# A change to a kernel

A Trainium2 kernel in raw Bass. Each change is traced through the code before it is run; then its result is given, and at the end why.

## The inputs

From the reference program:

~~~python
D_MODEL = 1024
BATCH = 1
SEQ = 512
DEPTH = 1
DEC_BATCH = 1
DEC_SEQ = 1024
PAST_LEN = 128
HEAD_DIM = 64
H_A = 8
KV_A = 2
G_A = H_A // KV_A
H_B = 8
KV_B = 2
G_B = H_B // KV_B
D_A = H_A * HEAD_DIM
D_B = H_B * HEAD_DIM
D_MIX = D_A + D_B
IN_COLS = (H_A + 2 * KV_A + H_B + 2 * KV_B) * HEAD_DIM
WINDOW = 128
BLOCK = 128
KSPAN = BLOCK + 2 * WINDOW
NUM_BUCKETS = 32
MAX_DISTANCE = 128
GRID_W = 64
ROPE_THETA = 10000.0
AX_PAIRS = HEAD_DIM // 4
N_EXPERTS = 16
CAPACITY_FACTOR = 2
D_EXPERT = 512
D_PLE = 256
EPS = 1e-6
NEG = -1e30
kernel_name = "hymba_hybrid_encoder_ec_moe"
_drawn_inputs = setup_inputs
def setup_inputs(seed: int = 0) -> dict:
    key = jax.random.key(seed)
    ks = jax.random.split(key, 24)
    f = jnp.float32
    def nrm(k, shape, scale):
        return jax.random.normal(k, shape, f) * scale
    def gain(k, shape):
        return 1.0 + 0.02 * jax.random.normal(k, shape, f)
    return {
        "x_prompt": nrm(ks[0], (BATCH, SEQ, D_MODEL), 1.0),
        "x_sample": nrm(ks[1], (DEC_BATCH, DEC_SEQ, D_MODEL), 1.0),
        "p_prompt": nrm(ks[2], (DEPTH, BATCH, SEQ, D_PLE), 1.0),
        "p_sample": nrm(ks[3], (DEPTH, DEC_BATCH, DEC_SEQ, D_PLE), 1.0),
        "g_attn": gain(ks[4], (DEPTH, D_MODEL)),
        "w_in": nrm(ks[5], (DEPTH, D_MODEL, IN_COLS), D_MODEL ** -0.5),
        "sink_a": nrm(ks[6], (DEPTH, H_A), 0.5),
        "rel_bias": nrm(ks[7], (NUM_BUCKETS, H_A), 0.5),
        "gq_b": gain(ks[8], (DEPTH, HEAD_DIM)),
        "gk_b": gain(ks[9], (DEPTH, HEAD_DIM)),
        "g_out_a": gain(ks[10], (DEPTH, D_A)),
        "g_out_b": gain(ks[11], (DEPTH, D_B)),
        "w_out": nrm(ks[12], (DEPTH, D_MIX, D_MODEL), D_MIX ** -0.5),
        "g_ffn": gain(ks[13], (DEPTH, D_MODEL)),
        "w_router": nrm(ks[14], (DEPTH, D_MODEL, N_EXPERTS), D_MODEL ** -0.5),
        "w_gate": nrm(ks[15], (DEPTH, N_EXPERTS, D_MODEL, D_EXPERT), D_MODEL ** -0.5),
        "w_up": nrm(ks[16], (DEPTH, N_EXPERTS, D_MODEL, D_EXPERT), D_MODEL ** -0.5),
        "w_down": nrm(ks[17], (DEPTH, N_EXPERTS, D_EXPERT, D_MODEL), D_EXPERT ** -0.5),
        "g_ple": gain(ks[18], (DEPTH, D_MODEL)),
        "w_ple_gate": nrm(ks[19], (DEPTH, D_MODEL, D_MODEL), D_MODEL ** -0.5),
        "w_ple_proj": nrm(ks[20], (DEPTH, D_PLE, D_MODEL), D_PLE ** -0.5),
        "g_final": gain(ks[21], (D_MODEL,)),
    }
def setup_inputs(seed=0):
    import zlib
    import numpy as np
    out = dict(_drawn_inputs(seed))
    spreads = {}
    factors = {'sink_a': 8.0,
     'gq_b': 4.538,
     'gk_b': 4.208,
     'g_out_a': 4.457,
     'g_out_b': 4.335,
     'g_ffn': 4.518,
     'g_ple': 8.0,
     'g_final': 2.746}
    for name, (base, spread) in spreads.items():
        noise = np.random.default_rng([zlib.crc32(name.encode()), seed]).standard_normal(out[name].shape)
        drawn = base * np.exp(spread * noise) if base else spread * noise
        out[name] = __import__('jax').numpy.asarray(drawn.astype(out[name].dtype))
    for name, factor in factors.items():
        out[name] = (out[name] * factor).astype(out[name].dtype)
    return out
~~~

## The kernel

This version passes the check below. Parts that the changes do not touch are left out, as marked.

~~~python
from contextlib import ExitStack
import numpy as np
import concourse.bass as bass
from concourse import mybir
F32 = mybir.dt.float32
F32R = mybir.dt.float32r
U32 = mybir.dt.uint32
ALU = mybir.AluOpType
ACT = mybir.ActivationFunctionType
AX = mybir.AxisListType
P = 128
T_SAMPLE, T_PROMPT = 1024, 512
TOKENS = T_SAMPLE + T_PROMPT
TILES = TOKENS // P
SAMPLE_TILES = T_SAMPLE // P
D = 1024
KC = D // P
HD = 64
# ... lines 19 to 21 left out
QKV = 2 * (HEADS + 2 * KV) * HD
QK_B = (HEADS + KV) * HD
BANK = 512
SCALE = HD ** -0.5
BUCKETS = 32
SPAN = 3 * P
REL = 4 * P
NEG = -1e30
EXPERTS = 16
D_EXPERT = 512
D_PLE = 256
EPS = 1e-6
GRID_W = 64
# ... lines 35 to 37 left out
        self.nc, self.ctx, self.stage = nc, ctx, stage
        self.held = []
        ctx.callback(self.give_back)
    def sb(self, name, shape, dt=F32):
        return self.ctx.enter_context(self.nc.sbuf_tensor(f"{self.stage}_{name}", shape, dt))
    def ps(self, name, shape, dt=F32):
        return self.ctx.enter_context(self.nc.psum_tensor(f"{self.stage}_{name}", shape, dt))
    def sem(self, name):
        self.held.append(self.nc.alloc_semaphore(f"{self.stage}_{name}"))
        return self.held[-1]
# ... lines 48 to 50 left out
    def sems(self, name, n):
        return [self.sem(f"{name}{i}") for i in range(n)]
def make_identity(pool, ident, cleared, ready):
    pool.memset(ident[:], 0.0).then_inc(cleared, 1)
    pool.wait_ge(cleared, 1)
    pool.affine_select(out=ident[:], in_=ident[:], compare_op=ALU.not_equal, fill=1.0, base=0,
                       pattern=[[-1, P]], channel_multiplier=1).then_inc(ready, 1)
def over_tiles(engine, tile, n, ahead=0, lag=0):
# ... lines 59 to 66 left out
        sb, sem, sems = a.sb, a.sem, a.sems
# ... lines 68 to 70 left out
        ident = sb("ident", [P, P])
# ... lines 72 to 99 left out
        p_out = a.ps("p_out", [P, QKV])
        p_qk = a.ps("p_qk", [P, 2, 4, P])
        w_landed = sems("w_landed", 2)
        g_landed, cleared, ident_ready, consts = sem("g_landed"), sem("cleared"), sem("ident_ready"), sem("consts")
# ... lines 104 to 106 left out
        xT_made, h_hi_made, h_lo_made, mm_done = sem("xT_made"), sem("h_hi_made"), sem("h_lo_made"), sem("mm_done")
        act_step, dve_step, pool_step = sem("act_step"), sem("dve_step"), sem("pool_step")
        qk_round, qk_copied = sem("qk_round"), sem("qk_copied")
        sp_turn = sem("sp_turn")
        q_stored, k_stored, v_stored = sem("q_stored"), sem("k_stored"), sems("v_stored", 2)
        block = ctx.enter_context(nc.Block())
# ... lines 113 to 142 left out
            def load(t, s):
                row = sp.snap(t * P)
                sp.wait_ge(squared, t - 1)
                sp.wait_ge(normed, t - 1)
                sp.sem_inc(sp_turn, 1)
                sp.dma_start(x_sb[:, s, :], x[bass.ds(row, P), :]).then_inc(x_landed[s], 16)
# ... lines 149 to 196 left out
            def high(t, s, first):
                act.wait_ge(xT_made, t + 1)
                if not first:
                    act.wait_ge(mm_done, (t - 1) * 3)
                act.activation(h_hi[:, s, :, :], p_xT[:], ACT.Copy).then_inc(h_hi_made, 1)
# ... lines 202 to 266 left out
            def low(t, s):
                dve.wait_ge(h_hi_made, t + 1)
                dve.tensor_tensor(h_lo[:, s, :, :], p_xT[:], h_hi[:, s, :, :].bitcast(F32),
                                  ALU.subtract).then_inc(h_lo_made, 1)
# ... lines 271 to 399 left out
        out_sb, rows = a.sb("outside", [HEADS, REL]), a.sb("rows", [HEADS, REL])
        p_rows = a.ps("p_rows", [HEADS, REL])
        landed, looked, added, stored = a.sem("landed"), a.sem("looked"), a.sem("added"), a.sem("stored")
        block = ctx.enter_context(nc.Block())
# ... lines 404 to 413 left out
        def _(pe):
            pe.wait_ge(landed, 48)
            pe.matmul(p_rows[:], table[:], hot_sb[:], start=True, stop=True).then_inc(looked, 1)
        @block.vector
        def _(dve):
            dve.wait_ge(looked, 1)
            dve.tensor_tensor(rows[:], p_rows[:], out_sb[:], ALU.add).then_inc(added, 1)
def attend(nc, stage, tile0, n, qT_d, kT_d, v_d, rel_d, sink, g_mix, mixed_d):
# ... lines 422 to 424 left out
    with ExitStack() as ctx:
        a = Arena(nc, ctx, stage)
        sb, sem, sems = a.sb, a.sem, a.sems
        ident = sb("ident", [P, P])
        bias = sb("bias", [P, HEADS, SPAN])
# ... lines 430 to 442 left out
        ntop = sb("ntop", [P, 2, 2 * HEADS])
        total = sb("total", [P, 2, 2 * HEADS])
# ... lines 445 to 457 left out
        cleared, ident_ready, halves = sem("cleared"), sem("ident_ready"), sem("halves")
# ... lines 459 to 466 left out
        sp_turn, dve_turn = sem("sp_turn"), sem("dve_turn")
        A, B = 0, 1
# ... lines 469 to 478 left out
        block = ctx.enter_context(nc.Block())
# ... lines 480 to 489 left out
        def run(engine, tile):
            tile(0, 0, True, False)
            with engine.Fori(0, (n - 2) // 2) as m:
                tile(m * 2 + 1, 1, False, False)
                tile(m * 2 + 2, 0, False, False)
            tile(n - 1, 1, False, True)
# ... lines 496 to 515 left out
            def store(i, g):
                row = tok + i * P if isinstance(i, int) else sp.snap(i * P + tok)
                sp.wait_ge(mixed_made[g], i + 1)
                sp.sem_inc(sp_turn, 1)
                rows = slice(row, row + P) if isinstance(i, int) else bass.ds(row, P)
                sp.dma_start(mixed_d[rows, g * BANK:(g + 1) * BANK], mixed[g][:]).then_inc(stored[g], 16)
# ... lines 522 to 530 left out
            def step(i, s, last=False):
                load(i + 1, 1 - s, False, last)
                store(i - 1, A)
                store(i - 1, B)
# ... lines 535 to 740 left out
            def rows(i, g):
                dve.wait_ge(o_turned[g], i + 1)
                dve.wait_ge(share_made[g], i + 1)
                dve.tensor_tensor(o[g][:].rearrange("p (k g) d -> p g k d", k=KV),
                                  p_ot[:].rearrange("p g (k d) -> p g k d", k=KV),
                                  share[g][:].rearrange("p (k g) -> p g k", k=KV).unsqueeze(3)
                                  .broadcast_to([P, GROUP, KV, HD]), ALU.mult).then_inc(o_made[g], 1)
# ... lines 748 to 805 left out
class Weights:
    def __init__(self, a, name, chunks, cols, ring):
        self.chunks, self.cols, self.ring = chunks, cols, ring
        self.raw = a.sb(f"{name}_raw", [P, ring, cols])
        self.hi = a.sb(f"{name}_hi", [P, chunks, cols], F32R)
        self.lo = a.sb(f"{name}_lo", [P, chunks, cols], F32R)
        self.landed = a.sems(f"{name}_landed", ring)
        self.hi_made, self.lo_made = a.sem(f"{name}_hi_made"), a.sem(f"{name}_lo_made")
    def load(self, sp, w):
        for k in range(self.chunks):
            if k >= self.ring:
                sp.wait_ge(self.lo_made, k - self.ring + 1)
            sp.dma_start(self.raw[:, k % self.ring, :], w[k * P:(k + 1) * P, :]).then_inc(
                self.landed[k % self.ring], 16)
    def high(self, act, k):
        act.wait_ge(self.landed[k % self.ring], 16 * (k // self.ring + 1))
        act.activation(self.hi[:, k, :], self.raw[:, k % self.ring, :], ACT.Copy).then_inc(self.hi_made, 1)
    def low(self, dve, k):
# ... lines 824 to 830 stand in the diff
        w = Weights(a, "w", KC, D, 2)
        w_r = sb("w_r", [P, KC, EXPERTS])
        ident = sb("ident", [P, P])
        g_all = sb("g_all", [P, D])
        nhalf, eps = sb("nhalf", [P, 1]), sb("eps", [P, 1])
        m_sb, x_sb = sb("m", [P, 2, D]), sb("x", [P, 2, D])
        m_hi, m_lo = sb("m_hi", [P, 2, KC, P], F32R), sb("m_lo", [P, 2, KC, P], F32R)
        x1, h_sb = sb("x1", [P, 2, D]), sb("h", [P, 2, D])
        sq = sb("sq", [P, D], mybir.dt.bfloat16)
# ... lines 840 to 849 stand in the diff
         logits_made, ntop_made, exp_made, share_made, aff_made, affT_made, affT_out) = (sem(n) for n in (
# ... lines 851 to 868 stand in the diff
            return not isinstance(t, int) or t >= n
        def before(t, s):
            return (t - s) * 8
        @block.sync
        def _(sp):
            def rows(t):
                return slice(t * P, (t + 1) * P) if isinstance(t, int) else bass.ds(sp.snap(t * P), P)
            def load(t, s):
                at = rows(t)
# ... lines 878 to 880 left out
                sp.dma_start(m_sb[:, s, :], mixed_d[at, :]).then_inc(m_landed[s], 16)
                if later(t, 2):
                    sp.wait_ge(x1_made, t - 1)
                    sp.sem_inc(sp_turn, 1)
                sp.dma_start(x_sb[:, s, :], x[at, :]).then_inc(x_landed[s], 16)
            def store(t, s):
                at = rows(t)
                sp.wait_ge(x1_made, t + 1)
                sp.sem_inc(sp_turn, 1)
                sp.dma_start(acc_d[at, :], x1[:, s, :]).then_inc(x1_stored[s], 16)
# ... lines 891 to 924 stand in the diff
            pool.memset(nhalf[:], -0.5).then_inc(consts, 1)
            pool.memset(eps[:], EPS).then_inc(consts, 1)
            pool.wait_ge(consts, 2)
            def root(t, s):
                pool.wait_ge(squared, t + 1)
# ... lines 930 to 938 stand in the diff
                act.wait_ge(mT_made, t + 1)
                if later(t, 2):
                    act.wait_ge(mm_done, (t - 1) * 2)
                act.activation(m_hi[:, s, :, :], p_mT[:], ACT.Copy).then_inc(m_hi_made, 1)
            def square(t, s):
                act.wait_ge(x1_made, t + 1)
                if later(t, 1):
                    act.wait_ge(squared, t)
                act.activation(sq[:], x1[:, s, :], ACT.Square, scale=D ** -0.5, accum_out=ss[:, s, :]).then_inc(
                    squared, 1)
            def copy_hT(t):
                act.wait_ge(hT_made, t + 1)
                if later(t, 1):
                    act.wait_ge(logits_made, t)
# ... lines 953 to 976 stand in the diff
                dve.wait_ge(m_hi_made, t + 1)
                dve.tensor_tensor(m_lo[:, s, :, :], p_mT[:], m_hi[:, s, :, :].bitcast(F32),
                                  ALU.subtract).then_inc(m_lo_made, 1)
            def add_x(t, s):
                dve.wait_ge(mm_done, t * 2 + 2)
                dve.wait_ge(x_landed[s], before(t, s) + 16)
                if later(t, 2):
                    dve.wait_ge(x1_stored[s], before(t, s))
                dve.tensor_tensor(x1[:, s, :], p_out[:], x_sb[:, s, :], ALU.add).then_inc(x1_made, 1)
            def norm(t, s):
                dve.wait_ge(rooted, t + 1)
                if later(t, 2):
                    dve.wait_ge(h_stored[s], before(t, s))
                dve.scalar_tensor_tensor(out=h_sb[:, s, :], in0=x1[:, s, :], scalar=rinv[:, s, :], in1=g_all[:],
# ... lines 991 to 997 stand in the diff
                dve.wait_ge(share_made, t + 1)
                if later(t, 1):
                    dve.wait_ge(affT_made, t)
# ... lines 1001 to 1014 stand in the diff
                    top(t - 2)
                if inside(t - 1):
                    norm(t - 1, 1 - s)
                if inside(t - 2):
                    affinity(t - 2)
            for k in range(KC):
# ... lines 1021 to 1028 stand in the diff
                pe.wait_ge(m_landed[s], before(t, s) + 16)
                if later(t, 1):
                    pe.wait_ge(m_lo_made, t)
                for k in range(KC):
                    mm = pe.transpose(p_mT[:, k, :], m_sb[:, s, k * P:(k + 1) * P], ident[:])
                mm.then_inc(mT_made, 1)
            def product(t, s, c):
# ... lines 1036 to 1039 left out
                cols = slice(c * BANK, (c + 1) * BANK)
                for k in range(KC):
                    if isinstance(t, int) and t == 0 and c == 0:
                        pe.wait_ge(w.lo_made, k + 1)
                    for n, (m, ww) in enumerate(((m_hi, w.hi), (m_hi, w.lo), (m_lo, w.hi))):
                        mm = pe.matmul(p_out[:, cols], m[:, s, k, :], ww[:, k, cols],
                                       start=(k == 0 and n == 0), stop=(k == KC - 1 and n == 2))
                mm.then_inc(mm_done, 1)
            def turn_h(t, s):
                pe.wait_ge(h_made, t + 1)
                if later(t, 1):
                    pe.wait_ge(hT_out, t)
                for k in range(KC):
                    mm = pe.transpose(p_hT[:, k, :], h_sb[:, s, k * P:(k + 1) * P], ident[:])
                mm.then_inc(hT_made, 1)
            def logits(t):
                pe.wait_ge(hT_out, t + 1)
# ... lines 1057 to 1070 stand in the diff
                if inside(t):
                    turn_m(t, s)
                if inside(t - 3):
                    turn_aff(t - 3)
                if inside(t - 2):
                    turn_h(t - 2, s)
                if inside(t - 1):
# ... lines 1078 to 1245 stand in the diff
    FC = D_EXPERT // P
    UNIT = FC * BANK
    RAW, SPLIT, PER = 6, 3, 6
    UNITS = PER * E
    X_ROUNDS, H_ROUNDS = 3, 2
    ROUNDS = X_ROUNDS + H_ROUNDS
    with ExitStack() as ctx:
        a = Arena(nc, ctx, "moe")
        sb, sem, sems = a.sb, a.sem, a.sems
        ident = sb("ident", [P, P])
# ... lines 1256 to 1262 left out
        ys, yr = sb("ys", [S, D]), sb("yr", [R, D])
# ... lines 1264 to 1266 left out
        cleared, ident_ready = sem("cleared"), sem("ident_ready")
        sp_turn, pe_turn = sem("sp_turn"), sem("pe_turn")
        raw_landed = sems("raw_landed", RAW)
        hi_made, lo_made = sem("hi_made"), sem("lo_made")
        unit_done, pair_done = sem("unit_done"), sem("pair_done")
        xs_landed, xr_landed = sem("xs_landed"), sem("xr_landed")
# ... lines 1273 to 1276 left out
        ys_added, yr_added = sem("ys_added"), sem("yr_added")
        block = ctx.enter_context(nc.Block())
# ... lines 1279 to 1290 left out
        def inside(e):
            return not is_int(e) or 0 <= e < E
        def later(e, n):
            return not is_int(e) or e >= n
# ... lines 1295 to 1308 left out
        def _(sp):
            def step(e):
                for j, n, at in units(e):
                    if j < 4:
                        w, row = (w_gate if j % 2 == 0 else w_up), e
                    else:
                        w, row = w_down, e - 1
# ... lines 1316 to 1328 left out
        @block.gpsimd
        def _(pool):
            make_identity(pool, ident, cleared, ident_ready)
            def gather(e):
                if e:
                    pool.wait_ge(t_done, x_round(e - 1) + X_ROUNDS)
# ... lines 1335 to 1343 stand in the diff
                    pool.indirect_dma_start(out=acc_d, out_offset=bass.IndirectOffsetOnAxis(
                        ap=slots[0:rows, col:col + 1], axis=0), in_=y[:], in_offset=None,
                        compute_op=ALU.add).then_inc(added, 16)
            for e in range(3):
                gather(e)
            for e in range(E):
# ... lines 1350 to 1352 left out
            pool.wait_ge(ys_added, 16 * E)
# ... lines 1354 to 1362 left out
        def _(act):
            def split(e, t):
                n, at = to_split(e, t)
# ... lines 1366 to 1409 left out
        def _(dve):
            def split(e, t):
                n, at = to_split(e, t)
                if at is None:
                    return
                dve.wait_ge(hi_made, n + 1)
                dve.tensor_tensor(w_lo[:, at % SPLIT], raw[:, at % RAW], w_hi[:, at % SPLIT].bitcast(F32),
                                  ALU.subtract).then_inc(lo_made, 1)
# ... lines 1418 to 1428 left out
            def multiply_prompt(e):
                dve.wait_ge(silu_made, e * 2 + 2)
                dve.tensor_tensor(hid_r[:], p_gu[R:2 * R, :], silu_r[R:2 * R, :], ALU.mult).then_inc(mul_made, 1)
            def hidden_low(e):
                dve.wait_ge(h_hi_made, e + 1)
                dve.tensor_tensor(hT_lo[:], p_t[:, 0, :].rearrange("p (f c) -> p f c", c=S), hT_hi[:].bitcast(F32),
                                  ALU.subtract).then_inc(t_out, 1)
                dve.wait_ge(t_done, h_round(e) + 2)
                dve.tensor_copy(hT_r[:], p_t[:, 1, 0:FC * R].rearrange("p (f c) -> p f c", c=R)).then_inc(t_out, 1)
            def weigh(e, q):
                if q < 2:
                    dve.wait_ge(unit_done, down_done(e) + q)
# ... lines 1441 to 1447 stand in the diff
                gate = gates[rows, col + e:col + e + 1] if is_int(e) else gates[rows, bass.ds(e + col, 1)]
                dve.tensor_scalar(y[:, q % 2 * BANK:(q % 2 + 1) * BANK], src, gate, None, ALU.mult).then_inc(weighed, 1)
            def step(e):
                if inside(e):
                    for t in (3, 4, 5):
                        split(e, t)
# ... lines 1454 to 1474 left out
        def _(pe):
# ... lines 1476 to 1548 left out
def embed_out(nc, acc_d, ple_d, w_pg, g_ple, g_final, y):
    with ExitStack() as ctx:
        a = Arena(nc, ctx, "tail")
        sb, sem, sems = a.sb, a.sem, a.sems
        w = Weights(a, "w", KC, D, 2)
        ident = sb("ident", [P, P])
# ... lines 1555 to 1562 left out
        p_T, p_out = a.ps("p_T", [P, KC, P]), a.ps("p_out", [P, 2, D])
        cleared, ident_ready, consts, g_landed = sem("cleared"), sem("ident_ready"), sem("consts"), sem("g_landed")
        x_landed, e_landed, sp_turn = sems("x_landed", 3), sems("e_landed", 2), sem("sp_turn")
        IN, OUT = 0, 1
        squared, meaned, rooted = sems("squared", 2), sems("meaned", 2), sems("rooted", 2)
        normed, T_made, hi_made, lo_made, mm_done, gated, scaled, x3_made, y_made = (
            sem(n) for n in ("normed", "T_made", "hi_made", "lo_made", "mm_done", "gated", "scaled", "x3_made",
                             "y_made"))
        y_stored = sems("y_stored", 2)
        block = ctx.enter_context(nc.Block())
        N = TILES
        ROUND = 6
        def later(t, n):
            return not isinstance(t, int) or t >= n
# ... lines 1577 to 1585 left out
        def inside(t):
            return not isinstance(t, int) or 0 <= t < N
# ... lines 1588 to 1597 left out
            def store(t):
                sp.wait_ge(y_made, t + 1)
                sp.dma_start(y[t * P:(t + 1) * P, :], y_sb[:, t % 2, :]).then_inc(y_stored[t % 2], 16)
# ... lines 1601 to 1642 left out
            def high(t):
                s = t % 2
                act.wait_ge(T_made, t + 1)
                if t >= 2:
                    act.wait_ge(mm_done, 2 * (t - 1))
                act.activation(h_hi[:, s], p_T[:], ACT.Copy).then_inc(hi_made, 1)
# ... lines 1649 to 1684 left out
            def low(t):
                s = t % 2
                dve.wait_ge(hi_made, t + 1)
                dve.tensor_tensor(h_lo[:, s], p_T[:], h_hi[:, s].bitcast(F32), ALU.subtract).then_inc(lo_made, 1)
# ... lines 1689 to 1718 left out
        def _(pe):
# ... lines 1720 to 1727 left out
            def product(t, c):
# ... lines 1729 to 1733 left out
                cols = slice(c * BANK, (c + 1) * BANK)
                for k in range(KC):
                    if t == 0 and c == 0:
                        pe.wait_ge(w.lo_made, k + 1)
                    for n, (h, ww) in enumerate(((h_hi, w.hi), (h_hi, w.lo), (h_lo, w.hi))):
                        mm = pe.matmul(p_out[:, s, cols], h[:, s, k, :], ww[:, k, cols],
# ... lines 1740 to 1748 left out
def encoder_layer(nc, i, y):
    def scratch(name, shape):
        return nc.dram_tensor(name, shape, F32).ap()
    qT_d = scratch("qT_d", (TOKENS, 2 * HEADS * P))
    kT_d = scratch("kT_d", (P, 4 * KV, TOKENS))
    v_d = scratch("v_d", (TOKENS, 2 * KV * HD))
    rel_d = scratch("rel_d", (P, HEADS, REL + P))
# ... lines 1756 to 1772 stand in the diff
    rel = np.arange(-(2 * P - 1), 2 * P + 1)
    half = BUCKETS // 2
    exact = half // 2
    n = np.abs(rel)
    ratio = np.log(np.maximum(n, 1).astype(np.float32) / np.float32(exact)) / np.float32(np.log(P / exact))
    large = np.minimum(exact + (ratio * np.float32(half - exact)).astype(np.int32), half - 1)
# ... lines 1779 to 1783 left out
def rope_rows():
    pos = np.arange(T_SAMPLE)
    freqs = np.float32(ROPE_THETA) ** (-np.arange(HD // 4, dtype=np.float32) / np.float32(HD // 4))
    row, col = (pos // GRID_W).astype(np.float32), (pos % GRID_W).astype(np.float32)
# ... lines 1788 to 1790 left out
    rows = np.concatenate([cos, sin], axis=1).astype(np.float32)
    return np.concatenate([rows, rows[:T_PROMPT]])
def kernel(**inputs):
# ... lines 1794 to 1798 left out
    at = np.cumsum([0, a_q, a_kv, a_kv, a_q, a_kv, a_kv])
# ... lines 1800 to 1820 left out
~~~

## The check

Each version is built for the chip and then run in the instruction-level simulator with its race detector on. The run must end, and the outputs must be finite and agree with the reference within bounds. A version can fail by a data race, a semaphore race, a deadlock, NaN or inf, wrong values, a read of memory that it has not written, or a refusal by the build. The simulator fills memory that was never written with NaN and refuses most reads of bytes that still belong to an earlier tile.

## Change 1, to the kernel above

~~~diff
--- before.py
+++ after.py
@@ -824,7 +824,10 @@
         dve.wait_ge(self.hi_made, k + 1)
         dve.tensor_tensor(self.lo[:, k, :], self.raw[:, k % self.ring, :], self.hi[:, k, :].bitcast(F32),
                           ALU.subtract).then_inc(self.lo_made, 1)
-def mix_out(nc, x, mixed_d, w_out, g_ffn, w_router, acc_d, h_d, aff_d):
+def mix_and_route(nc, x, mixed_d, w_out, g_ffn, w_router, p, w_pp, acc_d, h_d, ple_d, gates, slots):
+    CAP = [2 * T_SAMPLE // EXPERTS, 2 * T_PROMPT // EXPERTS]
+    COLS = [slice(0, T_SAMPLE), slice(T_SAMPLE, TOKENS)]
+    PC = D_PLE // P
     with ExitStack() as ctx:
         a = Arena(nc, ctx, "mix")
         sb, sem, sems = a.sb, a.sem, a.sems
@@ -840,10 +843,20 @@
         ss, mean, rinv = sb("ss", [P, 2, 1]), sb("mean", [P, 2, 1]), sb("rinv", [P, 2, 1])
         hT = sb("hT", [P, KC, P])
         ntop, e_r, total, share = sb("ntop", [P, 1]), sb("e_r", [P, EXPERTS]), sb("total", [P, 1]), sb("share", [P, 1])
-        aff, affT = sb("aff", [P, EXPERTS]), sb("affT", [EXPERTS, 2, P])
-        p_mT, p_hT = a.ps("p_mT", [P, KC, P]), a.ps("p_hT", [P, KC, P])
-        p_out = a.ps("p_out", [P, D])
-        p_r, p_aff = a.ps("p_r", [P, BANK]), a.ps("p_aff", [P, BANK])
+        aff = sb("aff", [P, EXPERTS])
+        work = sb("work", [EXPERTS, 2, TOKENS])
+        best, at = sb("best", [EXPERTS, 2, P]), sb("at", [EXPERTS, 2, P], U32)
+        at_f = sb("at_f", [EXPERTS, 2, P])
+        w_p = Weights(a, "w_p", PC, D, PC)
+        p_sb = sb("p", [P, 2, D_PLE])
+        pT = sb("pT", [P, 2, PC, P])
+        pT_hi, pT_lo = sb("pT_hi", [P, 2, PC, P], F32R), sb("pT_lo", [P, 2, PC, P], F32R)
+        ple = sb("ple", [P, 2, D])
+        p_big = a.ps("p_big", [P, 2, D])
+        p_out, p_mT = p_big[:, 0, :], p_big[:, 1, :].rearrange("p (k q) -> p k q", k=KC)
+        p_hT = a.ps("p_hT", [P, KC, P])
+        p_small, p_pT = a.ps("p_small", [P, BANK]), a.ps("p_pT", [P, 2, PC * P])
+        p_r, p_aff, p_slots = p_small[:, 0:EXPERTS], p_small[0:EXPERTS, P:2 * P], p_small[:, 2 * P:2 * P + 4 * EXPERTS]
         cleared, ident_ready, consts, g_landed = sem("cleared"), sem("ident_ready"), sem("consts"), sem("g_landed")
         m_landed, x_landed, sp_turn = sems("m_landed", 2), sems("x_landed", 2), sem("sp_turn")
         (mT_made, m_hi_made, m_lo_made, mm_done, x1_made, squared, meaned, rooted, h_made, hT_made, hT_out,
@@ -851,18 +864,21 @@
              "mT_made", "m_hi_made", "m_lo_made", "mm_done", "x1_made", "squared", "meaned", "rooted", "h_made",
              "hT_made", "hT_out", "logits_made", "ntop_made", "exp_made", "share_made", "aff_made", "affT_made",
              "affT_out"))
-        x1_stored, h_stored, aff_stored = sems("x1_stored", 2), sems("h_stored", 2), sems("aff_stored", 2)
+        x1_stored, h_stored = sems("x1_stored", 2), sems("h_stored", 2)
+        found, indexed, struck = sems("found", 2), sems("indexed", 2), sems("struck", 2)
+        counted, moved, turned, handed = sem("counted"), sem("moved"), sem("turned"), sem("handed")
+        p_landed = sems("p_landed", 2)
+        pT_made, pT_out, pT_hi_made, pT_lo_made, ple_done, ple_out = (
+            sem(n) for n in ("pT_made", "pT_out", "pT_hi_made", "pT_lo_made", "ple_done", "ple_out"))
+        ple_stored = sems("ple_stored", 2)
         block = ctx.enter_context(nc.Block())
         N = TILES
-        def run(engine, step, start, lag):
-            begin = start + start % 2
-            for t in range(start, max(begin, 4)):
+        def run(engine, step, last):
+            for t in range(1, 4):
                 step(t, t % 2)
-            with engine.Fori(2, N // 2) as i:
+            with engine.Fori(2, last // 2) as i:
                 for k in range(2):
                     step(i * 2 + k, k)
-            for t in range(N, N + lag):
-                step(t, t % 2)
         def inside(t):
             return not isinstance(t, int) or 0 <= t < N
         def later(t, n):
@@ -891,34 +907,47 @@
                 sp.wait_ge(h_made, t + 1)
                 sp.sem_inc(sp_turn, 1)
                 sp.dma_start(h_d[at, :], h_sb[:, s, :]).then_inc(h_stored[s], 16)
-            def store_aff(t, s):
-                at = rows(t)
-                sp.wait_ge(affT_out, t + 1)
-                sp.sem_inc(sp_turn, 1)
-                sp.dma_start(aff_d[:, at], affT[:, s, :]).then_inc(aff_stored[s], 16)
             def step(t, s):
                 if inside(t + 1):
                     load(t + 1, 1 - s)
                 if inside(t - 1):
                     store(t - 1, 1 - s)
-                if inside(t - 3):
-                    store_aff(t - 3, 1 - s)
+            def load_p(t, s):
+                at = rows(t)
+                if later(t, 2):
+                    sp.wait_ge(pT_made, t - 1)
+                    sp.sem_inc(sp_turn, 1)
+                sp.dma_start(p_sb[:, s, :], p[at, :]).then_inc(p_landed[s], 16)
+            def store_ple(t, s):
+                at = rows(t)
+                sp.wait_ge(ple_out, t + 1)
+                sp.sem_inc(sp_turn, 1)
+                sp.dma_start(ple_d[at, :], ple[:, s, :]).then_inc(ple_stored[s], 16)
             for t in range(2):
                 load(t, t)
             sp.dma_start(g_all[:], g_ffn.partition_broadcast(P)).then_inc(g_landed, 16)
             sp.dma_start(w_r[:], w_router.rearrange("(k p) e -> p k e", p=P)).then_inc(g_landed, 16)
             w.load(sp, w_out)
+            w_p.load(sp, w_pp)
+            for t in range(2):
+                load_p(t, t)
             for t in range(1, 4):
                 step(t, t % 2)
             with sp.Fori(2, N // 2 - 1) as i:
                 for k in range(2):
                     step(i * 2 + k, k)
-            for t in range(N - 2, N + 3):
+            for t in range(N - 2, N + 1):
                 step(t, t % 2)
+            with sp.Fori(1, N // 2) as i:
+                for k in range(2):
+                    load_p(i * 2 + k, k)
+                    store_ple(i * 2 + k - 2, k)
+            for t in (N - 2, N - 1):
+                store_ple(t, t % 2)
             for s in range(2):
                 sp.wait_ge(x1_stored[s], 8 * N)
                 sp.wait_ge(h_stored[s], 8 * N)
-                sp.wait_ge(aff_stored[s], 8 * N)
+                sp.wait_ge(ple_stored[s], 8 * N)
         @block.gpsimd
         def _(pool):
             make_identity(pool, ident, cleared, ident_ready)
@@ -930,9 +959,16 @@
                 pool.tensor_tensor(mean[:, s, :], ss[:, s, :], eps[:], ALU.add).then_inc(meaned, 1)
                 pool.wait_ge(meaned, t + 1)
                 pool.tensor_tensor(rinv[:, s, :], mean[:, s, :], nhalf[:], ALU.pow).then_inc(rooted, 1)
+            def low_p(t, s):
+                pool.wait_ge(pT_hi_made, t + 1)
+                pool.tensor_tensor(pT_lo[:, s], pT[:, s], pT_hi[:, s].bitcast(F32), ALU.subtract).then_inc(
+                    pT_lo_made, 1)
             with pool.Fori(0, N // 2) as i:
                 for k in range(2):
                     root(i * 2 + k, k)
+            with pool.Fori(0, N // 2) as i:
+                for k in range(2):
+                    low_p(i * 2 + k, k)
         @block.scalar
         def _(act):
             def high(t, s):
@@ -953,24 +989,50 @@
                 act.activation(hT[:], p_hT[:], ACT.Copy).then_inc(hT_out, 1)
             def softmax(t):
                 act.wait_ge(ntop_made, t + 1)
-                act.activation(e_r[:], p_r[:, 0:EXPERTS], ACT.Exp, bias=ntop[:], accum_out=total[:]).then_inc(
+                act.activation(e_r[:], p_r, ACT.Exp, bias=ntop[:], accum_out=total[:]).then_inc(
                     exp_made, 1)
             def step(t, s):
                 if inside(t):
                     high(t, s)
                 if inside(t - 2):
                     copy_hT(t - 2)
-                if inside(t - 3):
-                    pass
                 if inside(t - 1):
                     square(t - 1, 1 - s)
                 if inside(t - 2):
                     softmax(t - 2)
+            def split_p(t, s):
+                act.wait_ge(pT_made, t + 1)
+                if later(t, 2):
+                    act.wait_ge(ple_done, t - 1)
+                act.activation(pT[:, s], p_pT[:, s, :].rearrange("p (k q) -> p k q", k=PC), ACT.Copy).then_inc(
+                    pT_out, 1)
+                act.wait_ge(pT_out, t + 1)
+                act.activation(pT_hi[:, s], pT[:, s], ACT.Copy).then_inc(pT_hi_made, 1)
+            def out_p(t, s):
+                act.wait_ge(ple_done, t + 1)
+                if later(t, 2):
+                    act.wait_ge(ple_stored[s], before(t, s))
+                act.activation(ple[:, s, :], p_big[:, s, :], ACT.Copy).then_inc(ple_out, 1)
             for k in range(KC):
                 w.high(act, k)
                 if k == 1:
                     high(0, 0)
-            run(act, step, 1, 3)
+            for k in range(PC):
+                w_p.high(act, k)
+            run(act, step, N)
+            split_p(0, 0)
+            split_p(1, 1)
+            step(N, 0)
+            for t in range(2):
+                out_p(t, t)
+                split_p(t + 2, t)
+            step(N + 1, 1)
+            with act.Fori(2, N // 2) as i:
+                for k in range(2):
+                    out_p(i * 2 + k - 2, k)
+                    split_p(i * 2 + k, k)
+            for t in (N - 2, N - 1):
+                out_p(t, t % 2)
         @block.vector
         def _(dve):
             def low(t, s):
@@ -991,7 +1053,7 @@
                                          op0=ALU.mult, op1=ALU.mult).then_inc(h_made, 1)
             def top(t):
                 dve.wait_ge(logits_made, t + 1)
-                dve.tensor_reduce(ntop[:], p_r[:, 0:EXPERTS], AX.X, ALU.max, negate=True).then_inc(ntop_made, 1)
+                dve.tensor_reduce(ntop[:], p_r, AX.X, ALU.max, negate=True).then_inc(ntop_made, 1)
             def affinity(t):
                 dve.wait_ge(exp_made, t + 1)
                 dve.reciprocal(share[:], total[:]).then_inc(share_made, 1)
@@ -1001,14 +1063,30 @@
                 dve.tensor_scalar(aff[:], e_r[:], share[:], None, ALU.mult).then_inc(aff_made, 1)
             def copy_aff(t, s):
                 dve.wait_ge(affT_made, t + 1)
-                if later(t, 2):
-                    dve.wait_ge(aff_stored[s], before(t, s))
-                dve.tensor_copy(affT[:, s, :], p_aff[0:EXPERTS, 0:P]).then_inc(affT_out, 1)
-            def step(t, s):
+                at = slice(t * P, (t + 1) * P) if isinstance(t, int) else bass.ds(t * P, P)
+                dve.tensor_copy(work[:, 0, at], p_aff).then_inc(affT_out, 1)
+            def search(g, first, last):
+                for n in range(first, last):
+                    r, operation = divmod(n, 3)
+                    eight = slice(8 * r, 8 * r + 8)
+                    here, there = work[:, r % 2, COLS[g]], work[:, 1 - r % 2, COLS[g]]
+                    if operation == 0:
+                        if r:
+                            dve.wait_ge(struck[g], r)
+                        else:
+                            dve.wait_ge(affT_out, (SAMPLE_TILES, TILES)[g])
+                        dve.max(best[:, g, eight], here).then_inc(found[g], 1)
+                    elif operation == 1:
+                        dve.wait_ge(found[g], r + 1)
+                        dve.max_index(at[:, g, eight], best[:, g, eight], here).then_inc(indexed[g], 1)
+                    elif 8 * r + 8 < CAP[g]:
+                        dve.match_replace(there, best[:, g, eight], here, -1.0).then_inc(struck[g], 1)
+            def step(t, s, g=0, first=0, last=0):
                 if inside(t):
                     low(t, s)
                 if inside(t - 3):
                     copy_aff(t - 3, 1 - s)
+                search(g, first, last)
                 if inside(t - 1):
                     add_x(t - 1, 1 - s)
                 if inside(t - 2):
@@ -1021,8 +1099,33 @@
                 w.low(dve, k)
                 if k == 1:
                     low(0, 0)
+            for k in range(PC):
+                w_p.low(dve, k)
             dve.wait_ge(g_landed, 32)
-            run(dve, step, 1, 3)
+            run(dve, step, N - 2)
+            step(N - 2, 0, 0, 0, 4)
+            search(0, 4, 7)
+            step(N - 1, 1, 0, 7, 11)
+            search(0, 11, 14)
+            step(N, 0, 0, 14, 16)
+            search(0, 16, 17)
+            step(N + 1, 1)
+            search(0, 17, 18)
+            step(N + 2, 0)
+            search(0, 18, 3 * CAP[0] // 8)
+            search(1, 0, 3 * CAP[1] // 8)
+            for g in range(2):
+                dve.wait_ge(indexed[g], CAP[g] // 8)
+                dve.tensor_copy(at_f[:, g, 0:CAP[g]], at[:, g, 0:CAP[g]]).then_inc(counted, 1)
+            dve.tensor_copy(best[:, 1, CAP[1]:2 * CAP[1]], best[:, 1, 0:CAP[1]]).then_inc(moved, 1)
+            dve.wait_ge(counted, 2)
+            dve.tensor_scalar(at_f[:, 1, 0:CAP[1]], at_f[:, 1, 0:CAP[1]], float(T_SAMPLE), None, ALU.add).then_inc(
+                moved, 1)
+            dve.wait_ge(turned, 1)
+            dve.tensor_copy(gates[:], p_slots[:, 0:2 * EXPERTS]).then_inc(handed, 1)
+            for g in range(2):
+                dve.tensor_copy(slots[0:CAP[g], g * EXPERTS:(g + 1) * EXPERTS],
+                                p_slots[0:CAP[g], (2 + g) * EXPERTS:(3 + g) * EXPERTS]).then_inc(handed, 1)
         @block.tensor
         def _(pe):
             def turn_m(t, s):
@@ -1057,14 +1160,14 @@
                 if later(t, 1):
                     pe.wait_ge(exp_made, t)
                 for k in range(KC):
-                    mm = pe.matmul(p_r[:, 0:EXPERTS], hT[:, k, :], w_r[:, k, :], start=(k == 0),
+                    mm = pe.matmul(p_r, hT[:, k, :], w_r[:, k, :], start=(k == 0),
                                    stop=(k == KC - 1))
                 mm.then_inc(logits_made, 1)
             def turn_aff(t):
                 pe.wait_ge(aff_made, t + 1)
                 if later(t, 1):
                     pe.wait_ge(affT_out, t)
-                pe.transpose(p_aff[0:EXPERTS, 0:P], aff[:], ident[:]).then_inc(affT_made, 1)
+                pe.transpose(p_aff, aff[:], ident[:]).then_inc(affT_made, 1)
             def step(t, s):
                 if inside(t - 1):
                     product(t - 1, 1 - s, 0)
@@ -1078,168 +1181,56 @@
                     product(t - 1, 1 - s, 1)
                 if inside(t - 2):
                     logits(t - 2)
-            pe.wait_ge(ident_ready, 1)
-            turn_m(0, 0)
-            pe.wait_ge(g_landed, 32)
-            run(pe, step, 1, 3)
-def route(nc, p, w_pp, aff_d, ple_d, gates, slots):
-    ROWS = 32 + EXPERTS
-    CAP = 2 * T_SAMPLE // EXPERTS
-    ROUNDS = CAP // 8
-    PC = D_PLE // P
-    with ExitStack() as ctx:
-        a = Arena(nc, ctx, "route")
-        sb, sem, sems = a.sb, a.sem, a.sems
-        ident = sb("ident", [P, P])
-        work = sb("work", [ROWS, 2, T_SAMPLE])
-        best = sb("best", [ROWS, CAP])
-        at = sb("at", [ROWS, CAP], U32)
-        at_f = sb("at_f", [ROWS, CAP])
-        w = Weights(a, "w", PC, D, PC)
-        p_sb = sb("p", [P, 2, D_PLE])
-        pT = sb("pT", [P, 2, PC, P])
-        pT_hi, pT_lo = sb("pT_hi", [P, 2, PC, P], F32R), sb("pT_lo", [P, 2, PC, P], F32R)
-        ple = sb("ple", [P, 2, D])
-        p_pT = a.ps("p_pT", [P, 2, BANK])
-        p_out = a.ps("p_out", [P, 2, D])
-        p_slots = a.ps("p_slots", [P, 2, 2 * P])
-        cleared, ident_ready, blank = sem("cleared"), sem("ident_ready"), sem("blank")
-        aff_landed, found, indexed, struck = sem("aff_landed"), sem("found"), sem("indexed"), sem("struck")
-        counted, moved, turned = sem("counted"), sem("moved"), sem("turned")
-        p_landed, sp_turn = sems("p_landed", 2), sem("sp_turn")
-        pT_made, pT_out, hi_made, lo_made, mm_done, ple_out = (
-            sem(n) for n in ("pT_made", "pT_out", "hi_made", "lo_made", "mm_done", "ple_out"))
-        ple_stored = sems("ple_stored", 2)
-        block = ctx.enter_context(nc.Block())
-        N = TILES
-        @block.sync
-        def _(sp):
-            for t in range(2):
-                sp.dma_start(p_sb[:, t, :], p[t * P:(t + 1) * P, :]).then_inc(p_landed[t], 16)
-            w.load(sp, w_pp)
-            sp.wait_ge(blank, 1)
-            sp.dma_start(work[0:EXPERTS, 0, :], aff_d[:, 0:T_SAMPLE]).then_inc(aff_landed, 16)
-            sp.dma_start(work[32:ROWS, 0, 0:T_PROMPT], aff_d[:, T_SAMPLE:]).then_inc(aff_landed, 16)
-            def store(t, s):
-                row = slice(t * P, (t + 1) * P) if isinstance(t, int) else bass.ds(sp.snap(t * P), P)
-                sp.wait_ge(ple_out, t + 1)
-                sp.sem_inc(sp_turn, 1)
-                sp.dma_start(ple_d[row, :], ple[:, s, :]).then_inc(ple_stored[s], 16)
-            def load(t, s):
-                row = bass.ds(sp.snap(t * P), P)
-                sp.wait_ge(pT_made, t - 1)
-                sp.sem_inc(sp_turn, 1)
-                sp.dma_start(p_sb[:, s, :], p[row, :]).then_inc(p_landed[s], 16)
-            with sp.Fori(1, N // 2) as i:
-                for k in range(2):
-                    load(i * 2 + k, k)
-                    store(i * 2 + k - 2, k)
-            for t in (N - 2, N - 1):
-                store(t, t % 2)
-            for s in range(2):
-                sp.wait_ge(ple_stored[s], 8 * N)
-        @block.gpsimd
-        def _(pool):
-            pool.memset(work[:, 0, :], -1.0).then_inc(blank, 1)
-            make_identity(pool, ident, cleared, ident_ready)
-            def low(t, s):
-                pool.wait_ge(hi_made, t + 1)
-                pool.tensor_tensor(pT_lo[:, s], pT[:, s], pT_hi[:, s].bitcast(F32), ALU.subtract).then_inc(
-                    lo_made, 1)
-            with pool.Fori(0, N // 2) as i:
-                for k in range(2):
-                    low(i * 2 + k, k)
-        @block.scalar
-        def _(act):
-            for k in range(PC):
-                w.high(act, k)
-            def split(t, s, first):
-                act.wait_ge(pT_made, t + 1)
-                if not first:
-                    act.wait_ge(mm_done, t - 1)
-                act.activation(pT[:, s], p_pT[:, s, 0:PC * P].rearrange("p (k q) -> p k q", k=PC),
-                               ACT.Copy).then_inc(pT_out, 1)
-                act.wait_ge(pT_out, t + 1)
-                act.activation(pT_hi[:, s], pT[:, s], ACT.Copy).then_inc(hi_made, 1)
-            def out(t, s, first):
-                act.wait_ge(mm_done, t + 1)
-                if not first:
-                    act.wait_ge(ple_stored[s], (t - s) * 8)
-                act.activation(ple[:, s, :], p_out[:, s, :], ACT.Copy).then_inc(ple_out, 1)
-            split(0, 0, True)
-            split(1, 1, True)
-            out(0, 0, True)
-            split(2, 0, False)
-            out(1, 1, True)
-            split(3, 1, False)
-            with act.Fori(2, N // 2) as i:
-                for k in range(2):
-                    out(i * 2 + k - 2, k, False)
-                    split(i * 2 + k, k, False)
-            for t in (N - 2, N - 1):
-                out(t, t % 2, False)
-        @block.tensor
-        def _(pe):
-            def turn(t, s, first):
-                pe.wait_ge(p_landed[s], (t - s) * 8 + 16)
-                if not first:
+            def turn_p(t, s):
+                pe.wait_ge(p_landed[s], before(t, s) + 16)
+                if later(t, 2):
                     pe.wait_ge(pT_out, t - 1)
                 for k in range(PC):
                     mm = pe.transpose(p_pT[:, s, k * P:(k + 1) * P], p_sb[:, s, k * P:(k + 1) * P], ident[:])
                 mm.then_inc(pT_made, 1)
-            def product(t, s, first):
-                pe.wait_ge(lo_made, t + 1)
-                if not first:
+            def product_p(t, s):
+                pe.wait_ge(pT_lo_made, t + 1)
+                if later(t, 2):
                     pe.wait_ge(ple_out, t - 1)
+                elif t == 0:
+                    pe.wait_ge(w_p.lo_made, PC)
+                    pe.wait_ge(x1_made, N)
                 for c in range(2):
                     cols = slice(c * BANK, (c + 1) * BANK)
                     for k in range(PC):
-                        for n, (m, ww) in enumerate(((pT_hi, w.hi), (pT_hi, w.lo), (pT_lo, w.hi))):
-                            mm = pe.matmul(p_out[:, s, cols], m[:, s, k, :], ww[:, k, cols],
+                        for n, (m, ww) in enumerate(((pT_hi, w_p.hi), (pT_hi, w_p.lo), (pT_lo, w_p.hi))):
+                            mm = pe.matmul(p_big[:, s, cols], m[:, s, k, :], ww[:, k, cols],
                                            start=(k == 0 and n == 0), stop=(k == PC - 1 and n == 2))
-                mm.then_inc(mm_done, 1)
+                mm.then_inc(ple_done, 1)
             pe.wait_ge(ident_ready, 1)
-            turn(0, 0, True)
-            turn(1, 1, True)
-            pe.wait_ge(w.lo_made, PC)
-            product(0, 0, True)
-            turn(2, 0, False)
-            product(1, 1, True)
-            turn(3, 1, False)
-            with pe.Fori(2, N // 2) as i:
+            turn_m(0, 0)
+            pe.wait_ge(g_landed, 32)
+            run(pe, step, N)
+            turn_p(0, 0)
+            turn_p(1, 1)
+            step(N, 0)
+            for t in range(2):
+                product_p(t, t)
+                turn_p(t + 2, t)
+            step(N + 1, 1)
+            product_p(2, 0)
+            turn_p(4, 0)
+            step(N + 2, 0)
+            product_p(3, 1)
+            turn_p(5, 1)
+            with pe.Fori(3, N // 2) as i:
                 for k in range(2):
-                    product(i * 2 + k - 2, k, False)
-                    turn(i * 2 + k, k, False)
+                    product_p(i * 2 + k - 2, k)
+                    turn_p(i * 2 + k, k)
             for t in (N - 2, N - 1):
-                product(t, t % 2, False)
-            pe.wait_ge(moved, 1)
-            pe.wait_ge(counted, 2)
-            pe.transpose(p_slots[:, 0, 0:ROWS], best[:], ident[0:ROWS, 0:ROWS])
-            pe.transpose(p_slots[:, 1, 0:ROWS], at_f[:], ident[0:ROWS, 0:ROWS]).then_inc(turned, 1)
-        @block.vector
-        def _(dve):
-            for k in range(PC):
-                w.low(dve, k)
-            dve.wait_ge(aff_landed, 32)
-            for r in range(ROUNDS):
-                eight = slice(8 * r, 8 * r + 8)
-                here, there = r % 2, 1 - r % 2
-                if r:
-                    dve.wait_ge(struck, r)
-                dve.max(best[:, eight], work[:, here, :]).then_inc(found, 1)
-                dve.wait_ge(found, r + 1)
-                dve.max_index(at[:, eight], best[:, eight], work[:, here, :]).then_inc(indexed, 1)
-                if r < ROUNDS - 1:
-                    dve.match_replace(work[:, there, :], best[:, eight], work[:, here, :], -1.0).then_inc(struck, 1)
-            dve.wait_ge(indexed, ROUNDS)
-            dve.tensor_copy(at_f[:], at[:]).then_inc(counted, 1)
-            half = CAP // 2
-            dve.tensor_copy(best[32:ROWS, half:CAP], best[32:ROWS, 0:half]).then_inc(counted, 1)
-            dve.wait_ge(counted, 2)
-            dve.tensor_scalar(at_f[32:ROWS, :], at_f[32:ROWS, :], float(T_SAMPLE), None, ALU.add).then_inc(moved, 1)
-            dve.wait_ge(turned, 1)
-            dve.tensor_copy(gates[:], p_slots[:, 0, 0:ROWS]).then_inc(counted, 1)
-            dve.tensor_copy(slots[:], p_slots[:, 1, 0:ROWS]).then_inc(counted, 1)
+                product_p(t, t % 2)
+            pe.wait_ge(moved, 2)
+            pe.wait_ge(affT_out, N)
+            for g in range(2):
+                pe.transpose(p_slots[:, g * EXPERTS:(g + 1) * EXPERTS], best[:, g, :], ident[0:EXPERTS, 0:EXPERTS])
+                mm = pe.transpose(p_slots[0:CAP[g], (2 + g) * EXPERTS:(3 + g) * EXPERTS], at_f[:, g, 0:CAP[g]],
+                                  ident[0:EXPERTS, 0:EXPERTS])
+            mm.then_inc(turned, 1)
 def experts(nc, h_d, acc_d, w_gate, w_up, w_down, gates, slots):
     S, R = 2 * T_SAMPLE // EXPERTS, 2 * T_PROMPT // EXPERTS
     E = EXPERTS
@@ -1335,9 +1326,9 @@
                 pool.indirect_dma_start(out=xs[:], out_offset=None, in_=h_d, in_offset=bass.IndirectOffsetOnAxis(
                     ap=slots[:, e:e + 1], axis=0)).then_inc(xs_landed, 16)
                 pool.indirect_dma_start(out=xr[:], out_offset=None, in_=h_d, in_offset=bass.IndirectOffsetOnAxis(
-                    ap=slots[0:R, 32 + e:33 + e], axis=0)).then_inc(xr_landed, 16)
+                    ap=slots[0:R, E + e:E + e + 1], axis=0)).then_inc(xr_landed, 16)
             def scatter(e):
-                for half, y, added, rows, col in ((0, ys, ys_added, S, e), (1, yr, yr_added, R, 32 + e)):
+                for half, y, added, rows, col in ((0, ys, ys_added, S, e), (1, yr, yr_added, R, E + e)):
                     pool.wait_ge(weighed, 4 * e + 2 * half + 2)
                     if e:
                         pool.wait_ge(added, 16 * e)
@@ -1441,7 +1432,7 @@
                     y, added, rows, src, col = ys, ys_added, slice(0, S), p_y[:, q, :], 0
                 else:
                     dve.wait_ge(pair_done, e * 3 + 5 if not is_int(e) or e < E - 1 else UNITS // 2)
-                    y, added, rows, col = yr, yr_added, slice((q - 2) * R, (q - 1) * R), 32
+                    y, added, rows, col = yr, yr_added, slice((q - 2) * R, (q - 1) * R), E
                     src = p_yr[rows, :]
                 if q % 2 == 0 and later(e, 1):
                     dve.wait_ge(added, e * 16)
@@ -1756,17 +1747,16 @@
     mixed_d = scratch("mixed_d", (TOKENS, D))
     acc_d = scratch("acc_d", (TOKENS, D))
     h_d = scratch("h_d", (TOKENS, D))
-    aff_d = scratch("aff_d", (EXPERTS, TOKENS))
     ple_d = scratch("ple_d", (TOKENS, D))
     with ExitStack() as ctx:
-        gates = ctx.enter_context(nc.sbuf_tensor("gates", [P, 32 + EXPERTS], F32))
-        slots = ctx.enter_context(nc.sbuf_tensor("slots", [P, 32 + EXPERTS], U32))
+        gates = ctx.enter_context(nc.sbuf_tensor("gates", [P, 2 * EXPERTS], F32))
+        slots = ctx.enter_context(nc.sbuf_tensor("slots", [P, 2 * EXPERTS], U32))
         project_inputs(nc, i["x"], i["w_in"], i["g_attn"], i["gqk"], i["rope"], qT_d, kT_d, v_d)
         bias_rows(nc, i["rel_bias"], i["hot"], i["outside"], rel_d)
         for stage, tile0, n in (("sample", 0, SAMPLE_TILES), ("prompt", SAMPLE_TILES, TILES - SAMPLE_TILES)):
             attend(nc, stage, tile0, n, qT_d, kT_d, v_d, rel_d, i["sink_a"], i["g_mix"], mixed_d)
-        mix_out(nc, i["x"], mixed_d, i["w_out"], i["g_ffn"], i["w_router"], acc_d, h_d, aff_d)
-        route(nc, i["p"], i["w_ple_proj"], aff_d, ple_d, gates, slots)
+        mix_and_route(nc, i["x"], mixed_d, i["w_out"], i["g_ffn"], i["w_router"], i["p"], i["w_ple_proj"], acc_d, h_d,
+                      ple_d, gates, slots)
         experts(nc, h_d, acc_d, i["w_gate"], i["w_up"], i["w_down"], gates, slots)
         embed_out(nc, acc_d, ple_d, i["w_ple_gate"], i["g_ple"], i["g_final"], y)
 def t5_buckets():
~~~

### Trace

1. Hunks in order.
- `mix_out` and `route` become `mix_and_route`.
- SBUF: `work [16,2,1536]`, `best`, `at`, `at_f`, `w_p`, `p`, `pT*` and `ple` join the stage; `affT` goes.
- PSUM: `p_big [P,2,D]` holds `p_out` and `p_mT`. `p_small` holds `p_r`, `p_aff` and `p_slots`. `p_pT` shrinks to `[P,2,256]`.
- Semaphores: `aff_stored` goes; `found`, `indexed`, `struck`, `moved`, `turned`, `handed`, `p_landed`, `pT_*` and `ple_*` arrive.
- `run` loses its lag; each engine writes its own tail.
- SP drops `store_aff` and adds `load_p`/`store_ple`. Pool adds `low_p`. ACT adds `split_p`/`out_p`. DVE adds `search` and the slot hand-over. PE adds `turn_p`/`product_p` and four final transposes.
- `experts` moves the prompt columns from 32 to `E`=16; `gates`/`slots` become 32 wide; `aff_d` goes.

2. Does PSUM fit? `p_big` is 8 KiB, four banks. `p_hT` is two, `p_small` one, `p_pT` one. The total is exactly eight. `p_out` takes the first two banks of `p_big` and `p_mT` the other two.

3. Does SBUF fit? The old stage: w 8+32+32 KiB, `g_all` 4, m/x 16, m_hi/m_lo 16, x1/h 16, `sq` 2, `hT` 4, small 1, about 131 KiB. New: `work` 12, best/at/at_f 3, `w_p` 24, p/pT 4, splits 4, `ple` 8, about 55 KiB. About 186 KiB is well below the roughly 208 KiB usable.

4. Are all tiles stepped? N=12. DVE runs 1..3, then `Fori(2,5)` gives 4..9, then 10..14 by hand. PE and ACT run 1..11; PE adds 12, 13, 14 and ACT 12, 13. ACT's last work is `copy_hT(11)` and `softmax(11)`, both in step 13. SP reaches 12 with `store(11)`. All are covered.

5. Does the tail deadlock?
- PE: `turn_p(0)`, `turn_p(1)`, step 12, `product_p(0)`, `turn_p(2)`, `product_p(1)`, `turn_p(3)`, step 13.
- ACT: `split_p(0)`, `split_p(1)`, step 12, `out_p(0)`, `split_p(2)`, `out_p(1)`, `split_p(3)`, step 13.
- `product_p(0)` needs `pT_lo_made` 1, hence Pool after `root(11)`, hence `square(11)` in ACT step 12, which precedes it. It also needs `x1_made` 12, from DVE step 12.
- `turn_p(2)` needs `p_landed[0]` 32. SP issues `load_p(2)` after `h_made` 12, also from DVE step 12.
- SP then waits `ple_out` 1 before `load_p(3)`; `out_p(0)` gives it before PE needs `turn_p(3)`.
- The middle trip i=3 on PE does `product_p(4)`, `turn_p(6)`; ACT `out_p(4)` follows its `ple_done` 5. The last trip ends with `turn_p(11)`, and products 10 and 11 close it. The final SP waits of 8·12=96 are six stores of 16. No cycle exists.

6. Is the search right? The sample search starts in DVE step 10, after `copy_aff(7)`, with `affT_out` at 8. For r=0, `max` reads `work[:,0,0:1024]` and `match_replace` writes plane 1. The next `max` waits `struck` 1. Round r=15 skips the replacement because 136<128 is false. Prompt copies land in columns 1024.., disjoint from the sample planes. The prompt search waits `affT_out` 12. Indices are relative to the slice, and 1024 is added to group 1 after `counted` 2.

7. Are the slots written before use? `best[:,1,64:128]` is copied from the first half, so gates for both prompt row halves exist. `slots[64:128,16:32]` is not written, and the indirect accesses read `slots[0:R, E+e]` only. PE waits `moved` 2, and DVE waits `turned` 1 before copying out. Each transpose has identity `ident[0:16,0:16]`, which matches 16 input partitions.

8. Is reuse of `p_big` safe? `product_p(0)` waits `x1_made` 12, so the last `add_x` has read `p_out`. `low(11)` precedes it on DVE and finished before `m_lo_made` 12. `pT` rewriting at t waits `ple_done` t-1, so tile t-2 has been consumed. `ple` waits `ple_stored`. These close.

9. Who shares the bank of `p_small`? `p_r` is columns 0..15 on 128 partitions and `p_aff` is columns 128..255 on partitions 0..15: one 2 KiB bank, first quadrant in common. The Trainium skill's PSUM page says two engines in one bank and quadrant at once collide even at disjoint columns, and that the guard must be by bank, not address. Before the change each had its own bank.

10. Which pairs are ordered? `turn_aff(t-3)` waits `aff_made`, which lies behind `exp_made`, so `top` and `softmax` of that tile have read `p_r`. DVE's `copy_aff(t-3)` precedes `top(t-2)`, so the ACT read of the next `p_r` comes later. The final `p_slots` writes wait `affT_out, N`.

11. Is `logits(t-2)` ordered after `copy_aff(t-3)`? In PE step t, `turn_aff(t-3)` is followed by `turn_h(t-2)`, `product(t-1,1)` and `logits(t-2)`. The waits of `logits` are `hT_out, t+1` and `exp_made, t` in its own index.
- With t=13: `logits(11)` needs `hT_out` 12 and `exp_made` 11. `copy_aff(10)` is in DVE step 13, after `search(0,16,17)`.
- `hT_out` 12 comes from `turn_h(11)`, fed by `norm(11)` in DVE step 12. `exp_made` 11 follows `top(10)`, also DVE step 12. Both precede `copy_aff(10)`.
- In this step no `product` lies between, since `inside(12)` is false, so the unprinted waits of `product` cannot help.
- `affT_out` is waited only by the next `turn_aff`.
So a PE write and a DVE read of one bank and quadrant have no order.

12. Does `p_pT` show the same? `[P,2,256]` fp32 is 2 KiB, so slots 0 and 1 share one bank where each had its own. `turn_p(6)` writes slot 0 after waiting `pT_out` 5, which is `split_p(4)`. `split_p(5)` on ACT reads slot 1 and raises `pT_out` to 6, which PE does not wait for there. `product_p(4)` just before waits `pT_lo_made` 5 and `ple_out` 3, neither of which covers `split_p(5)`. The pair is unordered on all full 128 partitions.

13. Would the pairs meet in time? Twelve 512-column matmuls separate the `p_pT` pair, and a turn plus an ACT copy separates the `p_small` pair, so overlap is unlikely on a typical schedule. A detector that asks for an order by bank reports both; one that looks only at simultaneous access or at bytes may not.

14. Weighing: counts, deadlock, capacity and values close. Two bank-sharing pairs lack any ordering wait. `p_pT` is ranked first: PE issues `turn_p(0)` and `turn_p(1)` back to back while `split_p(0)` needs only `pT_made` 1. `p_small` follows, already present in the early steps. The forecast is a data race by PSUM bank, with real doubt over whether the bank rule is applied without overlap in time.

Verdict before the run: it fails with a data race (chance of passing: 45 in 100).

### Result

The version failed with a data race.

~~~text
PsumBankConflict: PSUM bank conflict (core 0): PE WRITE(mix_p_small) and the earlier DVE READ(mix_p_small) both use PSUM bank 6, partitions 0-31, and nothing orders them: the earlier instruction is DVE instruction #834 and engine PE is only synchronized with DVE instructions through #832.
Prior Instruction I-6188 : DVE TensorCopy wait:S[mix_affT_made]>=1 out=[dt.float32@mix_work_set:[[3072, 16], [1, 128]]] in=[dt.float32@mix_p_small_set+128:[[512, 16], [1, 128]]]  update:S[mix_affT_out]++1
Current Instruction I-6710 :  PE Matmult wait:S[mix_exp_made]>=1 out=[dt.float32@mix_p_small_set:[[512, 128], [1, 16]]] in=[dt.float32@mix_w_r_set:[[128, 128], [1, 16]], dt.float32@mix_hT_set:[[1024, 128], [1, 128]]] start_tensor_calc=True stop_tensor_calc=False tile_size=(128, 128) tile_position=(0, 0) 
~~~

## Trying a fix

Step 11 found it: I-6188 (DVE #834, `affT_made` 1) is `copy_aff(0)`, I-6710 (`exp_made` 1) is `logits(1)`, sharing `p_small`, bank 6; PE is ordered only through #832. `logits` must wait for `affT_out`. Step 12's `p_pT` slip needs `pT_out` at t.

~~~diff
--- before.py
+++ after.py
@@ -1160,4 +1160,5 @@
                 if later(t, 1):
                     pe.wait_ge(exp_made, t)
+                    pe.wait_ge(affT_out, t)
                 for k in range(KC):
                     mm = pe.matmul(p_r, hT[:, k, :], w_r[:, k, :], start=(k == 0),
@@ -1184,6 +1185,6 @@
             def turn_p(t, s):
                 pe.wait_ge(p_landed[s], before(t, s) + 16)
-                if later(t, 2):
-                    pe.wait_ge(pT_out, t - 1)
+                if later(t, 1):
+                    pe.wait_ge(pT_out, t)
                 for k in range(PC):
                     mm = pe.transpose(p_pT[:, s, k * P:(k + 1) * P], p_sb[:, s, k * P:(k + 1) * P], ident[:])
~~~

`logits(t)` now follows `copy_aff(t - 1)`, which DVE reaches before `top(t)`, so no cycle arises. `turn_p(t)` follows `split_p(t - 1)`, whose own wait is `ple_done` t-2, from a product PE issued earlier; `turn_p(1)` needs only `split_p(0)`, ahead of ACT step 12. Both counts are reached exactly. The remaining risk is a second fault in the tail or the expert stage, which the early stop hid; a pass is likely. Chance of passing: 85 in 100.

The patched version passed the check.

The run confirms that both waits pass the check without deadlock; the patched version was not run on a chip. The patch cures the fault. It gives up overlap of `turn_p(t)` with `split_p(t - 1)`; that hunk was not tested alone, so no run shows that it is needed. The forecast's "`turn_p(1)` needs only `split_p(0)`" is false: it also waits for `p_landed[1]`. Likewise `split_p(t - 1)` also waits for `pT_made` t, not just `ple_done`.

## Why change 1 failed

The deciding rule, in the check and in the Trainium skill's PSUM page, is order by bank and 32-partition quadrant, even for disjoint columns. Before the change `p_r` and `p_aff` had separate banks, which protected the same instruction order. A chip could be harmed: that page says a PE write overlapping a VectorE read raises `PSUM_COLLISION` and can corrupt the read. Whether these two meet in time was not run.

The trace in hindsight. The forecast was right. Step 11 showed the pair at t=13; it arises already in PE step 3.

False statements:
- Step 5, "The middle trip i=3 on PE": PE's loop is `Fori(3, N // 2)`, with trips 3, 4 and 5, so i=3 is its first trip; the work listed for it is right.
- Step 6, "136<128 is false": for r=15, `8 * r + 8` is 128; the skip still holds.
- Step 11, "`affT_out` is waited only by the next `turn_aff`": `search` and the final PE `pe.wait_ge(affT_out, N)` wait on it too, though neither orders this pair.
- Step 14, "`p_pT` is ranked first": `p_small` is met first, before any `turn_p`.

The result settles step 14's doubt: the check asks for order by bank. Step 12's pair was never reported by a run; the patched version orders it with `pe.wait_ge(pT_out, t)` from t=1. Step 8 needs none of the left-out waits of `product`: `x1_made` 12 comes from `add_x(11)`, which follows `low(11)` on DVE.

To carry over. When PSUM tensors that had separate banks are packed into one, list every pair of accesses by two engines to that bank and quadrant, disjoint columns included, and find the wait that orders each pair.
